# Input loads moved to the scalar queue, scatter spread over four PSUM banks, row adds split in two, and output stored per token tile with a store inside the overflow loop

A Trainium2 kernel in raw Bass, reviewed for correctness before it was run.

## The reference

~~~python
import math
import jax, jax.numpy as jnp
from jax import lax
import numpy as np
D_MODEL = 1024
BATCH = 1
SEQ = 256
DEPTH = 2
N_MIXERS = 3
NORM_EPS = 1e-6
ROPE_THETA = 500000.0
NEG_INF = -1e30
POS_OFFSET_MAX = 4096
DILATED_PAIRS = ((128, 1), (512, 4), (2048, 16))
A_GROUPS = len(DILATED_PAIRS)
A_HEAD_DIM = 128
A_HEADS = D_MODEL // A_HEAD_DIM
ROT_DIM = A_HEAD_DIM // 4
B_HEAD_DIM = 64
B_HEADS = D_MODEL // B_HEAD_DIM
B_DECAY_LORA = 64
B_ICLR_LORA = 64
B_GATE_LORA = 128
B_N_MU = 8
B_DECAY_SCALE = math.exp(-0.5)
B_GN_EPS = 64e-5
C_HEADS = D_MODEL // 64
C_Q_LORA = 384
C_KV_LORA = 128
C_NOPE = 64
C_ROPE = ROT_DIM
C_V = 64
Q_BLOCK = 128
D_FF = 2816
N_EXPERTS = 8
TOP_K = 2
D_FF_EXPERT = 3584
kernel_name = "hybrid_dilated_rwkv7_mla_moe_encoder"
def _count_layers(m, period):
    return (DEPTH - m + period - 1) // period
def rms_norm(x, g, eps=NORM_EPS):
    xf = x.astype(jnp.float32)
    y = xf * lax.rsqrt(jnp.mean(xf * xf, axis=-1, keepdims=True) + eps)
    return (y * g.astype(jnp.float32)).astype(x.dtype)
def rope_tables(positions, rot):
    inv_freq = ROPE_THETA ** (-jnp.arange(0, rot, 2, dtype=jnp.float32) / rot)
    ang = positions.astype(jnp.float32)[..., None] * inv_freq
    return jnp.cos(ang), jnp.sin(ang)
def apply_rope(x, cos, sin):
    half = cos.shape[-1]
    bshape = cos.shape[:2] + (1,) * (x.ndim - 3) + (half,)
    c = cos.reshape(bshape)
    s = sin.reshape(bshape)
    xr = x[..., :2 * half].astype(jnp.float32)
    x1, x2 = xr[..., :half], xr[..., half:]
    rot = jnp.concatenate([x1 * c - x2 * s, x2 * c + x1 * s], axis=-1).astype(x.dtype)
    return jnp.concatenate([rot, x[..., 2 * half:]], axis=-1)
def swiglu(h, w13, w2):
    gate, up = jnp.split(h @ w13, 2, axis=-1)
    return (jax.nn.silu(gate) * up) @ w2
def banded_attention(q, k, v, half):
    lead = q.shape[:-2]
    L, hd = q.shape[-2:]
    blk = half
    nb = -(-L // blk)
    lp = nb * blk
    nl = len(lead)
    qb = jnp.pad(q.astype(jnp.float32), [(0, 0)] * nl + [(0, lp - L), (0, 0)]).reshape(lead + (nb, blk, hd))
    def windows(t):
        tb = jnp.pad(t.astype(jnp.float32), [(0, 0)] * nl + [(blk, lp - L + blk), (0, 0)])
        tb = tb.reshape(lead + (nb + 2, blk, hd))
        return jnp.concatenate([tb[..., 0:nb, :, :], tb[..., 1:nb + 1, :, :], tb[..., 2:nb + 2, :, :]], axis=-2)
    kw = windows(k)
    vw = windows(v)
    qi = np.arange(nb)[:, None, None] * blk + np.arange(blk)[None, :, None]
    kj = (np.arange(nb)[:, None, None] - 1) * blk + np.arange(3 * blk)[None, None, :]
    mask = (np.abs(qi - kj) <= half) & (kj >= 0) & (kj < L)
    s = jnp.einsum('...nqd,...nkd->...nqk', qb, kw) * (hd ** -0.5)
    s = jnp.where(mask, s, NEG_INF)
    m = jnp.max(s, axis=-1, keepdims=True)
    p = jnp.exp(s - m)
    l = jnp.sum(p, axis=-1, keepdims=True)
    o = jnp.einsum('...nqk,...nkd->...nqd', p, vw) / l
    lse = (m + jnp.log(l))[..., 0]
    o = o.reshape(lead + (lp, hd))[..., :L, :]
    lse = lse.reshape(lead + (lp,))[..., :L]
    return o, lse
def dilated_attention(h, wqkv, qk_norm, wo, cos, sin):
    B, S, _ = h.shape
    qkv = (h @ wqkv).reshape(B, S, 3, A_GROUPS, A_HEADS, A_HEAD_DIM)
    q = apply_rope(rms_norm(qkv[:, :, 0], qk_norm[0][:, None, :]), cos, sin)
    k = apply_rope(rms_norm(qkv[:, :, 1], qk_norm[1][:, None, :]), cos, sin)
    v = qkv[:, :, 2]
    outs, lses = [], []
    for g, (window, dil) in enumerate(DILATED_PAIRS):
        half = window // (2 * dil)
        L = S // dil
        def to_sub(t):
            return t[:, :, g].reshape(B, L, dil, A_HEADS, A_HEAD_DIM).transpose(0, 2, 3, 1, 4)
        o, lse = banded_attention(to_sub(q), to_sub(k), to_sub(v), half)
        outs.append(o.transpose(0, 3, 1, 2, 4).reshape(B, S, A_HEADS, A_HEAD_DIM))
        lses.append(lse.transpose(0, 3, 1, 2).reshape(B, S, A_HEADS))
    alpha = jax.nn.softmax(jnp.stack(lses), axis=0)
    o = jnp.einsum('gbsh,gbshd->bshd', alpha, jnp.stack(outs))
    return o.reshape(B, S, A_HEADS * A_HEAD_DIM).astype(h.dtype) @ wo
def wkv_scan(r, w, k, v, a, b, reverse):
    B, S, H, N = r.shape
    def step(state, inp):
        r_t, w_t, k_t, v_t, a_t, b_t = inp
        sa = jnp.einsum('bhvk,bhk->bhv', state, a_t)
        state = state * w_t[:, :, None, :] + sa[..., None] * b_t[:, :, None, :] + v_t[..., None] * k_t[:, :, None, :]
        return state, jnp.einsum('bhvk,bhk->bhv', state, r_t)
    xs = tuple(jnp.moveaxis(t, 1, 0) for t in (r, w, k, v, a, b))
    _, ys = lax.scan(step, jnp.zeros((B, H, N, N), jnp.float32), xs, reverse=reverse)
    return jnp.moveaxis(ys, 0, 1)
def _heads(t):
    return t.reshape(t.shape[:-1] + (B_HEADS, B_HEAD_DIM))
def rwkv7_bidirectional(h, mu, w_rkv, w0, w1, w2, a0, a1, a2, g1, g2, k_k, k_a, r_k, ln_x, wo):
    B, S, D = h.shape
    f32 = jnp.float32
    zero = jnp.zeros_like(h[:, :1])
    d_f = jnp.concatenate([zero, h[:, :-1]], axis=1) - h
    d_b = jnp.concatenate([h[:, 1:], zero], axis=1) - h
    d_c = 0.5 * (d_f + d_b)
    shared = h[None] + d_c[None] * mu[:4, None, None, :]
    r, k, v = jnp.einsum('nbsd,nde->nbse', shared[:3], w_rkv)
    g = jax.nn.sigmoid(shared[3] @ g1) @ g2
    dirs = jnp.stack([d_f, d_b])
    x_w = h[None] + dirs * mu[4:6, None, None, :]
    x_a = h[None] + dirs * mu[6:8, None, None, :]
    z = w0[:, None, None, :] + jnp.einsum('nbsr,nrd->nbsd', jnp.tanh(jnp.einsum('nbsd,ndr->nbsr', x_w, w1)), w2)
    decay = _heads(jnp.exp(-B_DECAY_SCALE * jax.nn.sigmoid(z.astype(f32))))
    a = _heads(jax.nn.sigmoid((a0[:, None, None, :] + jnp.einsum('nbsr,nrd->nbsd', jnp.einsum('nbsd,ndr->nbsr', x_a, a1), a2)).astype(f32)))
    rf = _heads(r.astype(f32))
    kf = _heads(k.astype(f32))
    vf = _heads(v.astype(f32))
    kk = kf * _heads(k_k.astype(f32))
    kk = kk / jnp.maximum(jnp.sqrt(jnp.sum(kk * kk, axis=-1, keepdims=True)), 1e-12)
    k_dir = kf[None] * (1.0 + (a - 1.0) * _heads(k_a.astype(f32)))
    y_f = wkv_scan(rf, decay[0], k_dir[0], vf, -kk, kk * a[0], reverse=False)
    y_b = wkv_scan(rf, decay[1], k_dir[1], vf, -kk, kk * a[1], reverse=True)
    y = y_f + y_b
    mean = jnp.mean(y, axis=-1, keepdims=True)
    var = jnp.mean(jnp.square(y - mean), axis=-1, keepdims=True)
    y = ((y - mean) * lax.rsqrt(var + B_GN_EPS)).reshape(B, S, D) * ln_x[0].astype(f32) + ln_x[1].astype(f32)
    bonus = jnp.sum(rf[None] * k_dir * _heads(r_k.astype(f32)), axis=(0, -1))[..., None] * vf
    out = (y + bonus.reshape(B, S, D)) * g.astype(f32)
    return out.astype(h.dtype) @ wo
def dense_attention(q, k, v):
    B, S, H, dk = q.shape
    nb = S // Q_BLOCK
    scale = dk ** -0.5
    qb = q.astype(jnp.float32).reshape(B, nb, Q_BLOCK, H, dk).transpose(1, 0, 3, 2, 4)
    kt = k.astype(jnp.float32).transpose(0, 2, 1, 3)
    vt = v.astype(jnp.float32).transpose(0, 2, 1, 3)
    def block(qblk):
        p = jax.nn.softmax(jnp.einsum('bhqd,bhkd->bhqk', qblk, kt) * scale, axis=-1)
        return jnp.einsum('bhqk,bhkd->bhqd', p, vt)
    o = lax.map(block, qb)
    return o.transpose(1, 0, 3, 2, 4).reshape(B, S, H, v.shape[-1])
def mla(h, wa, qa_norm, kva_norm, wq_b, wkv_b, qk_norm, wo, cos, sin):
    B, S, _ = h.shape
    lat = h @ wa
    q_lat, kv_lat, k_rope = jnp.split(lat, [C_Q_LORA, C_Q_LORA + C_KV_LORA], axis=-1)
    q = (rms_norm(q_lat, qa_norm) @ wq_b).reshape(B, S, C_HEADS, C_ROPE + C_NOPE)
    kv = (rms_norm(kv_lat, kva_norm) @ wkv_b).reshape(B, S, C_HEADS, C_NOPE + C_V)
    k_nope, v = kv[..., :C_NOPE], kv[..., C_NOPE:]
    k = jnp.concatenate([jnp.broadcast_to(k_rope[:, :, None, :], (B, S, C_HEADS, C_ROPE)), k_nope], axis=-1)
    q = apply_rope(rms_norm(q, qk_norm[0]), cos, sin)
    k = apply_rope(rms_norm(k, qk_norm[1]), cos, sin)
    o = dense_attention(q, k, v)
    return o.reshape(B, S, C_HEADS * C_V).astype(h.dtype) @ wo
def moe_swiglu(h, router, w13, w2):
    B, S, D = h.shape
    t = h.reshape(B * S, D)
    logits = (t @ router).astype(jnp.float32)
    top_val, top_idx = lax.top_k(logits, TOP_K)
    gate = jax.nn.softmax(top_val, axis=-1)
    combine = jnp.einsum('tk,tke->te', gate, jax.nn.one_hot(top_idx, N_EXPERTS, dtype=jnp.float32))
    out = jnp.zeros_like(t)
    for e in range(N_EXPERTS):
        out = out + combine[:, e:e + 1].astype(t.dtype) * swiglu(t, w13[e], w2[e])
    return out.reshape(B, S, D)
def setup_inputs(seed: int = 0) -> dict:
    key = jax.random.key(seed)
    keys = iter(jax.random.split(key, 64))
    f32 = jnp.float32
    D = D_MODEL
    def nrm(shape, scale):
        return jax.random.normal(next(keys), shape, f32) * scale
    def gain(shape):
        return 1.0 + nrm(shape, 0.02)
    n_a = _count_layers(0, N_MIXERS)
    n_b = _count_layers(1, N_MIXERS)
    n_c = _count_layers(2, N_MIXERS)
    n_dense = _count_layers(0, 2)
    n_moe = _count_layers(1, 2)
    a_width = A_GROUPS * A_HEADS * A_HEAD_DIM
    x = nrm((BATCH, SEQ, D), 1.0)
    positions = jnp.arange(SEQ, dtype=jnp.int32)[None, :] + jax.random.randint(next(keys), (BATCH, 1), 0, POS_OFFSET_MAX, dtype=jnp.int32)
    return {
        "x": x,
        "positions": positions,
        "ln_mix": gain((DEPTH, D)),
        "ln_ffn": gain((DEPTH, D)),
        "a_wqkv": nrm((n_a, D, 3 * a_width), D ** -0.5),
        "a_qk_norm": gain((n_a, 2, A_GROUPS, A_HEAD_DIM)),
        "a_wo": nrm((n_a, A_HEADS * A_HEAD_DIM, D), (A_HEADS * A_HEAD_DIM) ** -0.5),
        "b_mu": jax.random.uniform(next(keys), (n_b, B_N_MU, D), f32),
        "b_wrkv": nrm((n_b, 3, D, D), D ** -0.5),
        "b_w0": nrm((n_b, 2, D), 1.0),
        "b_w1": nrm((n_b, 2, D, B_DECAY_LORA), D ** -0.5),
        "b_w2": nrm((n_b, 2, B_DECAY_LORA, D), B_DECAY_LORA ** -0.5),
        "b_a0": nrm((n_b, 2, D), 0.5),
        "b_a1": nrm((n_b, 2, D, B_ICLR_LORA), D ** -0.5),
        "b_a2": nrm((n_b, 2, B_ICLR_LORA, D), 0.5 * B_ICLR_LORA ** -0.5),
        "b_g1": nrm((n_b, D, B_GATE_LORA), D ** -0.5),
        "b_g2": nrm((n_b, B_GATE_LORA, D), B_GATE_LORA ** -0.5),
        "b_kk": 0.85 + nrm((n_b, D), 0.05),
        "b_ka": 1.0 + nrm((n_b, D), 0.05),
        "b_rk": nrm((n_b, D), 0.1),
        "b_lnx": jnp.stack([gain((n_b, D)), nrm((n_b, D), 0.02)], axis=1),
        "b_wo": nrm((n_b, D, D), D ** -0.5),
        "c_wa": nrm((n_c, D, C_Q_LORA + C_KV_LORA + C_ROPE), D ** -0.5),
        "c_qa_norm": gain((n_c, C_Q_LORA)),
        "c_kva_norm": gain((n_c, C_KV_LORA)),
        "c_wq_b": nrm((n_c, C_Q_LORA, C_HEADS * (C_ROPE + C_NOPE)), C_Q_LORA ** -0.5),
        "c_wkv_b": nrm((n_c, C_KV_LORA, C_HEADS * (C_NOPE + C_V)), C_KV_LORA ** -0.5),
        "c_qk_norm": gain((n_c, 2, C_ROPE + C_NOPE)),
        "c_wo": nrm((n_c, C_HEADS * C_V, D), (C_HEADS * C_V) ** -0.5),
        "f_w13": nrm((n_dense, D, 2 * D_FF), D ** -0.5),
        "f_w2": nrm((n_dense, D_FF, D), D_FF ** -0.5),
        "m_router": nrm((n_moe, D, N_EXPERTS), D ** -0.5),
        "m_w13": nrm((n_moe, N_EXPERTS, D, 2 * D_FF_EXPERT), D ** -0.5),
        "m_w2": nrm((n_moe, N_EXPERTS, D_FF_EXPERT, D), D_FF_EXPERT ** -0.5),
    }
def reference(x, positions, ln_mix, ln_ffn, a_wqkv, a_qk_norm, a_wo, b_mu, b_wrkv, b_w0, b_w1, b_w2, b_a0, b_a1, b_a2, b_g1, b_g2, b_kk, b_ka, b_rk, b_lnx, b_wo, c_wa, c_qa_norm, c_kva_norm, c_wq_b, c_wkv_b, c_qk_norm, c_wo, f_w13, f_w2, m_router, m_w13, m_w2):
    cos, sin = rope_tables(positions, ROT_DIM)
    for i in range(DEPTH):
        j = i // N_MIXERS
        kind = i % N_MIXERS
        h = rms_norm(x, ln_mix[i])
        if kind == 0:
            y = dilated_attention(h, a_wqkv[j], a_qk_norm[j], a_wo[j], cos, sin)
        elif kind == 1:
            y = rwkv7_bidirectional(h, b_mu[j], b_wrkv[j], b_w0[j], b_w1[j], b_w2[j], b_a0[j], b_a1[j], b_a2[j], b_g1[j], b_g2[j], b_kk[j], b_ka[j], b_rk[j], b_lnx[j], b_wo[j])
        else:
            y = mla(h, c_wa[j], c_qa_norm[j], c_kva_norm[j], c_wq_b[j], c_wkv_b[j], c_qk_norm[j], c_wo[j], cos, sin)
        x = x + y
        h = rms_norm(x, ln_ffn[i])
        f = i // 2
        if i % 2 == 0:
            x = x + swiglu(h, f_w13[f], f_w2[f])
        else:
            x = x + moe_swiglu(h, m_router[f], m_w13[f], m_w2[f])
    return x
_drawn_inputs = setup_inputs
def setup_inputs(seed=0):
    import zlib
    import numpy as np
    out = dict(_drawn_inputs(seed))
    spreads = {}
    factors = {}
    for name, (base, spread) in spreads.items():
        noise = np.random.default_rng([zlib.crc32(name.encode()), seed]).standard_normal(out[name].shape)
        drawn = base * np.exp(spread * noise) if base else spread * noise
        out[name] = __import__('jax').numpy.asarray(drawn.astype(out[name].dtype))
    for name, factor in factors.items():
        out[name] = (out[name] * factor).astype(out[name].dtype)
    return out
~~~

## The kernel before

This version passed the check below.

Parts that the change does not touch are left out, as marked.

~~~python
import math
from contextlib import ExitStack
import numpy as np
import concourse.bass as bass
from concourse import mybir
F32 = mybir.dt.float32
I32 = mybir.dt.int32
U32 = mybir.dt.uint32
ALU = mybir.AluOpType
ACT = mybir.ActivationFunctionType
AX = mybir.AxisListType.X
P = 128
D = 1024
S = 256
T = S // P
KB = D // P
EPS = 1e-6
NEG = -1e30
GROUPS = 3
HEAD = 128
ROT = 32
HG = 2
FF = 2816
FFE = 3584
EXPERTS = 8
RH = 64
RQ = 256
NQ = D // RQ
RHD = D // RH
COLS = (slice(0, RH), slice(RH, P))
QUADS = tuple(slice(32 * a, 32 * a + 32) for a in range(4))
LORA = 64
GN_EPS = 64e-5
DECAY = math.exp(-0.5)
BLK = 16
SLOT = 4096
UPS = 3 * (FFE // 512)
R = 6
U_QKV = 18
U_AWO = 2
U_FF = 17
U_RKV = 6
U_BWO = 2
U_DENSE = U_QKV + U_AWO + U_FF + U_RKV + U_BWO
U_EXPERT = 21
GE = FFE // 256
CAP = 96
OVER = 5
C_ID = 0
C_FREQ = C_ID + P
C_TRI = C_FREQ + 16
C_TIE = C_TRI + 8 * P
C_HALF = C_TIE + 64
C_ROW = C_HALF + 2
C_CEN = C_ROW + P
C_ALL = C_CEN + 4 * P
# ... lines 57 to 109 left out
def build(nc, x_in, pos_in, const_in, mask_in, vec_in, rows_in, qk_rows, qk_cols, wqkv, awo, wrkv, w0, w1, w2, a0, a1, a2,
          g1, g2, bwo, fw13, fw2, router, mw13, mw2, out):
    ctx = ExitStack()
    with ctx:
        arena = ctx.enter_context(nc.sbuf_tensor("arena", [P, 53200], F32))
        ps = ctx.enter_context(nc.psum_tensor("ps", [P, 8, 512], F32))
        def sem(name):
            return ctx.enter_context(nc.semaphore(name))
# ... lines 118 to 211 left out
        MIXES = ((0, d_c, mx[:, 0]), (4, d_f, mx[:, 1]), (6, d_f, d_f), (5, d_b, features(1)), (7, d_b, d_b), (3, d_c, features(2)),
# ... lines 213 to 215 left out
        GT = m.take(16, P)
# ... lines 217 to 272 left out
        SETS = ((0, 0), (0, 1), (1, 1), (1, 0))
# ... lines 274 to 281 left out
        in_x = [sem("in_x0"), sem("in_x1")]
        in_const, in_vec, in_small, in_mask, out_done = sem("in_ident"), sem("in_vec"), sem("in_small"), sem("in_mask"), sem("out_done")
        dve_step, act_step, pool_step = sem("dve_step"), sem("act_step"), sem("pool_step")
        rms_ss, rms_ms, rms_rt, rms_xn, rms_tp, rms_h = (sem("rms_" + n) for n in ("ss", "ms", "rt", "xn", "tp", "h"))
        tables, qkgain = sem("tables"), sem("qkgain")
        proj_ready, proj_taken = sem("proj_ready"), sem("proj_taken")
        sq_ready, ms_ready, rt_ready, qn_ready, rope_ready = (sem(n) for n in ("sq_ready", "ms_ready", "rt_ready", "qn_ready", "rope_ready"))
        qkT_ps, qkT_sb = sem("qkT_ps"), sem("qkT_sb")
        sc_ps, masked, maxed, prob_rdy, pT_ps, pT_sb, o_ps, o_sb = (sem(n) for n in ("sc_ps", "masked", "maxed", "prob_rdy", "pT_ps", "pT_sb", "o_ps", "o_sb"))
        oT_ps, oT_sb = sem("oT_ps"), sem("oT_sb")
        wo_ps, x_done = sem("wo_ps"), sem("x_done")
        gu_ps, sg_sb, hid_sb, dn_ps, dn_taken = (sem(n) for n in ("gu_ps", "sg_sb", "hid_sb", "dn_ps", "dn_taken"))
        lg_ps, lg_sb, lg_ex = (sem(n) for n in ("lg_ps", "lg_sb", "lg_ex"))
        chosen_ok, place_ps, over_ok = (sem(n) for n in ("chosen_ok", "place_ps", "over_ok"))
        pick_ok, pickT_ps, pickT_sb, picked_ps, picked_sb = (sem(n) for n in ("pick_ok", "pickT_ps", "pickT_sb", "picked_ps", "picked_sb"))
        up_ps, sge_sb, hide_sb, rows_turned, hidT_sb, down_ps, y_sb, back_ps, back_sb = (
            sem(n) for n in ("up_ps", "sge_sb", "hide_sb", "rows_turned", "hidT_sb", "down_ps", "result_sb", "back_ps", "back_sb"))
        experts_done = sem("experts_done")
        in_lora, d_ready, mix_ready, mix_ps, mix_sb, ones_ok = (sem(n) for n in ("in_lora", "d_ready", "mix_ready", "mix_ps", "mix_sb", "ones_ok"))
        rkv_ps, rkv_sb = sem("rkv_ps"), sem("rkv_sb")
        head_done = sem("head_done")
        gate_ps, gn_ms, gn_rt, db_ready = (sem(n) for n in ("gate_ps", "gn_ms", "gn_rt", "db_ready"))
        in_par = sem("in_par")
        in_rowA = [sem("in_rowA0"), sem("in_rowA1")]
        in_rowB = [sem("in_rowB0"), sem("in_rowB1")]
        class Pair:
            def __init__(self, name):
                self.ps, self.sb = sem(name + "_ps"), sem(name + "_sb")
        def chain(q, late, d):
            return q * 4 + late * 2 + d + 1
# ... lines 312 to 322 left out
        in_router = sem("in_router")
        xg_zero, xg_in, xe_in, yd_out, ya_in = (sem(n) for n in ("xg_zero", "xg_in", "xe_in", "yd_out", "ya_in"))
        to_ok, from_ok, added = sem("to_rows_ok"), sem("from_rows_ok"), sem("added")
        xg = nc.dram_tensor("xg", (EXPERTS * CAP + 2 * S, D), F32).ap()
        yd = nc.dram_tensor("yd", ((EXPERTS - 1) * CAP + 1, D), F32).ap()
# ... lines 328 to 353 left out
        H_DONE = (8, 24, 40, 56)
# ... lines 355 to 364 left out
        def wait_free_e(sp, u, i):
# ... lines 366 to 374 left out
            for t, per in per_turn.items():
                if s is t:
                    sp.wait_ge(s, i * per + (n - back * per))
        over_plan = expert_plan(0)
        over_uses = [len([v for v in range(U_EXPERT) if v % R == r]) for r in range(R)]
        uses = [len([u for u in range(MOE0 + EXPERTS * U_EXPERT) if u % R == r]) for r in range(R)]
        @block.sync
        def _(sp):
# ... lines 383 to 391 left out
                    s = unit(u).rearrange("p (k n) -> p k n", n=512)
                    halves(u, (s[:, :, 0:256], s[:, :, 256:512]), w13)
                else:
                    n = rows // P
                    s = unit(u)[:, 0:n * D].rearrange("p (k n) -> p k n", n=D)
                    halves(u, (s[:, 0:n // 2], s[:, n // 2:n]), (wd[:, 0:n // 2], wd[:, n // 2:n]))
            def wait_free(u):
                if u >= R:
                    s, n = free[u - R]
                    sp.wait_ge(s, n)
            for t in range(T):
                sp.dma_start(x[:, t, :], x_in[t * P:(t + 1) * P, :]).then_inc(in_x[t], 16)
            sp.dma_start(const[:, 0:C_TRI], const_in[:, 0:C_TRI]).then_inc(in_const, 16)
            sp.dma_start(vec, vec_in).then_inc(in_vec, 16)
            sp.dma_start(pos_i, pos_in).then_inc(in_small, 16)
            sp.dma_start(qkc, qk_cols).then_inc(in_small, 16)
            sp.dma_start(qkr, qk_rows.partition_broadcast(P)).then_inc(in_small, 16)
            for u in range(U_QKV):
                if u == 6:
                    sp.dma_start(const[:, C_TRI:C_ALL], const_in[:, C_TRI:C_ALL]).then_inc(in_mask, 16)
                    sp.dma_start(amask.rearrange("p t n -> p (t n)"), mask_in).then_inc(in_mask, 16)
                hg, g, kind = u // 9, u % 9 // 3, u % 3
                col = (kind * GROUPS + g) * D + hg * 512
                wait_free(u)
                square(u, wqkv[:, col:col + 512])
            for n in range(U_AWO):
                wait_free(U_QKV + n)
                square(U_QKV + n, awo[:, n * 512:(n + 1) * 512])
            f13 = fw13.rearrange("(k p) n -> p k n", p=P)
# ... lines 421 to 453 left out
            xd = nc.dram_tensor("xd", (16, 8, BLK, BLK), F32).ap()
            td = nc.dram_tensor("td", (16, 8, BLK, BLK), F32).ap()
            def key_rows(q):
                sp.dma_start(rowsA[q % 2], rows_in[0:3, q * RQ:(q + 1) * RQ].partition_broadcast(P)).then_inc(in_rowA[q % 2], 16)
            def gate_params(q):
                sp.dma_start(par_g[q % 2], g2[:, q * RQ:(q + 1) * RQ]).then_inc(in_rowB[q % 2], 16)
                sp.dma_start(rowsB[q % 2], rows_in[3:5, q * RQ:(q + 1) * RQ].partition_broadcast(P)).then_inc(in_rowB[q % 2], 16)
            def diagonal_blocks(q):
                sp.wait_ge(X.sb, 4 * (q + 1))
# ... lines 463 to 513 left out
            def next_rows(item, i):
                e, at = item[0], plans[item[0]].index(item[1:])
                if at == 10 and not (isinstance(i, int) and i * 2 + e == EXPERTS - 1):
                    sp.wait_ge(picked_sb, (i * 2 + e + 1) * 2)
                    sp.dma_start(xe[0:CAP], xg[bass.ds((i * 2 + e + 1) * CAP, CAP), :]).then_inc(xe_in, 16)
# ... lines 519 to 523 left out
                if item[3] == plans[0][9][2]:
                    sp.wait_ge(xg_in, 64)
                next_rows(item, 0)
            for i in range(1, EXPERTS // 2 - 1):
                for item in plan_e:
                    wait_free_e(sp, item[3], i)
                    expert_unit(item, i)
                    next_rows(item, i)
            for item in plan_e:
                wait_free_e(sp, item[3], EXPERTS // 2 - 1)
                expert_unit(item, EXPERTS // 2 - 1)
                next_rows(item, EXPERTS // 2 - 1)
            sp.wait_ge(over_ok, 1)
            many = sp.value_load(over_i[0:1, 0:1], min_val=0, max_val=OVER)
            with sp.Fori(0, OVER) as j:
                with sp.If(j < many):
                    e = sp.value_load(over_i[0:1, bass.ds(j + (OVER + 1), 1)], min_val=0, max_val=EXPERTS - 1)
                    sp.wait_ge(down_ps, j * (GE // 2) + EXPERTS * GE // 2)
                    freed = [(up_ps, 3 * (n // 2) + 3) if kind == "up" else (down_ps, n + 1) for kind, n, _ in over_plan]
                    for kind, n, u in over_plan:
                        if u >= R:
                            s, c = freed[u - R]
                            per = UPS if s is up_ps else GE // 2
                            sp.wait_ge(s, j * per + (EXPERTS * per + c))
                        tiled_unit(u, (mw13 if kind == "up" else mw2)[bass.ds(e, 1), n])
            sp.wait_ge(experts_done, 1)
            sp.dma_start(out.rearrange("(t p) n -> p t n", p=P), x).then_inc(out_done, 16)
            sp.wait_ge(out_done, 16)
        @block.tensor
        def _(pe):
            mm = pe.matmul
            def run(o, pairs, **kw):
                for n, (a, b) in enumerate(pairs):
                    last = mm(o, a, b, start=(n == 0), stop=(n == len(pairs) - 1))
                return last
            def by_halves(o, pairs):
                for n, (a, b) in enumerate(pairs):
                    for c in COLS:
                        last = mm(o[c], a[:, c], b, start=(n == 0), stop=(n == len(pairs) - 1))
                return last
# ... lines 564 to 578 left out
            def out_projection(n0, u0, srcT, ready, before_last):
# ... lines 580 to 582 left out
                for t in range(T):
                    for n in range(2):
                        if (t, n) == (1, 1):
                            before_last()
                        w = unit(u0 + n).rearrange("p (k n) -> p k n", n=512)
                        run(ps[:, 2 * n + t, :], [(srcT[:, k, t * P:(t + 1) * P], w[:, k, :]) for k in range(KB)]).then_inc(wo_ps, 1)
            def ff_units(plan, src, h0, taken, last_rows, before_last):
                gu0 = off_gu = 0
# ... lines 591 to 626 left out
                for t in range(T):
                    for h in range(2):
# ... lines 629 to 633 left out
                        last.then_inc(dn_ps, 1)
            pe.wait_ge(in_const, 16)
            rms_transposes(0, attn, 0, 0)
            rms_transposes(0, attn, 1, 0)
            for hg in range(HG):
# ... lines 639 to 666 left out
                def scores(j):
# ... lines 668 to 673 left out
                    run(ps[:, bank, S:S + P], [(qT[:, 1, h, q], kT[:, 1, h, q])])
                    run(ps[:, bank, S + P:512], [(qT[:, 2, h, q], kT[:, 2, h, q])]).then_inc(sc_ps, 1)
                scores(0)
                scores(1)
# ... lines 678 to 712 left out
            for j in range(5):
# ... lines 714 to 717 left out
                pe.wait_ge(mix_ready, (j + 2) * KB)
                run(ps[0:m_rows, j % 2, 0:S], [(w[:, k, :], MIXES[j + 1][2][:, k, :]) for k in range(KB)]).then_inc(mix_ps, 1)
            def project(c):
                j, n, t = c // 4, c // 2 % 2, c % 2
# ... lines 722 to 724 left out
                w = unit(RKV0 + 2 * j + n).rearrange("p (k n) -> p k n", n=512)
                run(ps[:, 6 + c % 2, :], [(MIXES[5 + j][2][:, k, t * P:(t + 1) * P], w[:, k, :]) for k in range(KB)]).then_inc(rkv_ps, 1)
            project(4)
            pe.wait_ge(mix_sb, 5)
# ... lines 729 to 823 left out
            def chain_of(q, late):
                turn = [16 * late]
                def four(done, of, by, width=P, rows=slice(0, P)):
                    bank = 5 + turn[0] % 3
                    turn[0] += 1
# ... lines 829 to 1024 left out
            for t in range(T):
                last = run(ps[:, 4, t * EXPERTS:(t + 1) * EXPERTS], [(hT[:, k, t * P:(t + 1) * P], rw[:, k, :]) for k in range(KB)])
            last.then_inc(lg_ps, 1)
            pe.wait_ge(chosen_ok, 1)
            run(ps[:, 5, 0:EXPERTS], [(tri(US), chosen[:, 0, :])])
            run(ps[:, 5, EXPERTS:2 * EXPERTS], [(tri(US), chosen[:, 1, :]), (ones, chosen[:, 0, :])])
            run(ps[:, 5, 2 * EXPERTS:3 * EXPERTS], [(ones, chosen[:, 0, :]), (ones, chosen[:, 1, :])]).then_inc(place_ps, 1)
            def pick_transposes(c, b, chosen):
                pe.wait_ge(pick_ok, chosen * 2)
                for t in range(T):
                    last = pe.transpose(ps[:, 4, t * P:(t + 1) * P], pick[:, b, t, :], ident)
                last.then_inc(pickT_ps, 1)
            def gather_half(b, half, width, back=None):
                if half and back is not None:
                    pe.wait_ge(pickT_sb, back)
                for k in range(4):
                    f = (4 * half + k) * P
                    last = run(ps[:, (7, 4)[half], k * P:k * P + width], [(xn[:, t, f:f + P], pick[:, b, t, 0:width]) for t in range(T)])
                last.then_inc(picked_ps, 1)
            def scatter(n, b, back, width):
                pe.wait_ge(y_sb, n * 2 + 4)
                pe.wait_ge(pickT_sb, back)
                for k in range(4):
                    t, h = k // 2, k % 2
                    if k >= 2:
                        pe.wait_ge(back_sb, back * 4 + (k - 5))
                    run(ps[:, (4, 7)[k % 2], :], [(pickT[0:width, b, t, :], yb[0:width, h * 512:(h + 1) * 512])]).then_inc(back_ps, 1)
            def expert(n, c, b, plan, landed, before_last=None):
                def down_halves(g, w, first, end):
                    for k in range(4):
                        for a, r in enumerate(COLS):
                            last = mm(ps[r, 5, :], hidT[:, g % 2, k, 0:64], w[:, k, a * 512:(a + 1) * 512],
                                      start=(first and k == 0), stop=(end and k == 3), skip_group_check=True)
                    return last
                def down_quarters(g, w, first, end):
                    for k in range(4):
                        for a, r in enumerate(QUADS):
                            last = mm(ps[r, 6, 0:256], hidT[:, g % 2, k, 64:CAP], w[:, k, a * 256:(a + 1) * 256],
                                      start=(first and k == 0), stop=(end and k == 3), skip_group_check=True)
                    return last
                pe.wait_ge(picked_sb, c * 2)
                pair = []
                for kind, g, u in plan:
                    if kind == "down" and g == GE // 2 - 1 and before_last:
                        before_last()
                    landed(u)
# ... lines 1071 to 1104 left out
            def one_expert(n, e, i, before_last=None):
                expert(n, n + 1, e, plans[e], lambda u: arrived(pe, u, i * (2 * U_EXPERT // R)), before_last)
            for i in range(EXPERTS // 2 - 1):
                for e in range(2):
# ... lines 1109 to 1115 left out
            with pe.Fori(0, OVER) as j:
                with pe.If(j < many):
                    def landed(u):
                        pe.wait_ge(slot_full[u % R], j * (32 * over_uses[u % R]) + 32 * (uses[u % R] + u // R + 1))
                    n = j + EXPERTS
                    pe.wait_ge(back_sb, j * 4 + 4)
                    pick_transposes(n + 1, 0, j + 3)
                    gather_half(0, 0, CAP)
                    gather_half(0, 1, CAP, j + 2)
                    expert(n, n + 1, 0, over_plan, landed)
                    scatter(n, 0, j + 2, CAP)
        @block.scalar
        def _(act):
            steps = Steps(act, act_step)
            def rms_squares(n, junk, added=None):
                for t in range(T):
                    if added:
                        act.wait_ge(added[0][t] if isinstance(added[0], list) else added[0], added[1 + t])
                    if t:
                        act.wait_ge(rms_ss, n * T + t)
                    act.activation(junk, x[:, t, :], ACT.Square, accum_out=stat[:, 4 * n + t:4 * n + t + 1]).then_inc(rms_ss, 1)
            def ff_gates(groups, gu0, off):
                for c in range(gu0, gu0 + 2 * groups):
                    act.wait_ge(gu_ps, off + (c + 1))
                    if not (isinstance(off, int) and c < 2):
                        act.wait_ge(hid_sb, off + (c - 1))
                    act.activation(sg[:, c % 2, :], ps[:, c % 4, 0:S], ACT.Silu).then_inc(sg_sb, 1)
# ... lines 1143 to 1147 left out
            for hg in range(HG):
                def move(j):
                    kind, g, t = j // 2 % 3, j // 6, j % 2
                    if kind < 2:
                        c = hg * 12 + g * 4 + j % 6
                        act.wait_ge(qkT_ps, c + 1)
                        act.activation((qT, kT)[kind][:, g, :, t * P:(t + 1) * P],
                                       ps[:, 2 + c % 2, :].rearrange("p (h n) -> p h n", h=4), ACT.Copy,
                                       scale=qkc[:, kind * 3 + g:kind * 3 + g + 1]).then_inc(qkT_sb, 1)
                for j in range(18):
                    c = hg * 18 + j
# ... lines 1159 to 1244 left out
            def head_turn(q):
                nq = q + 1 if q + 1 < NQ else None
                at = [0]
                def out_of(s, late, d, dst, width=P):
                    bank = 5 + at[0] % 3
                    at[0] += 1
                    if s:
                        act.wait_ge(s.ps, chain(q, late, d))
                        act.activation(dst.rearrange("p a b -> p (a b)"), ps[:, bank, 0:4 * width], ACT.Copy).then_inc(s.sb, 1)
                if nq:
                    gates_out(nq, 0)
# ... lines 1256 to 1334 left out
            def pickT_out(c, b):
                act.wait_ge(pickT_ps, c)
                act.activation(pickT[:, b].rearrange("p t n -> p (t n)"), ps[:, 4, 0:S], ACT.Copy).then_inc(pickT_sb, 1)
            def expert(n, stored, before_last=None):
                for j in range(UPS):
                    p = j // 3
# ... lines 1341 to 1347 left out
                act.wait_ge(down_ps, n * (GE // 2) + GE // 2)
                act.wait_ge(yd_out, stored)
                for a, r in enumerate(COLS):
                    last = act.activation(yb[0:RH, a * 512:(a + 1) * 512], ps[r, 5, :], ACT.Copy)
                last.then_inc(y_sb, 1)
            def store(n):
                act.wait_ge(y_sb, n * 2 + 4)
                act.dma_start(yd[bass.ds(n * CAP, CAP), :], yb[0:CAP]).then_inc(yd_out, 16)
            act.wait_ge(xg_zero, EXPERTS * 16)
            act.dma_start(yd[(EXPERTS - 1) * CAP:, :].rearrange("o (a n) -> (o a) n", n=P), zero[0:KB, :]).then_inc(yd_out, 16)
# ... lines 1358 to 1372 left out
        def _(dve):
# ... lines 1374 to 1383 left out
            def rms_rest(n, xn, gain, dst):
                for t in range(T):
                    rms_scale(n, t, xn)
                for b in range(4):
                    dve.wait_ge(rms_tp, 8 * n + 4 + b + 1)
                    for f in range(2):
                        k = 2 * b + f
                        o = dst[:, k, :].rearrange("p (r q l) -> p l q r", r=4, q=4)
                        src = ps[:, b, f * S:(f + 1) * S].rearrange("p (l q r) -> p l q r", q=4, r=4)
                        dve.tensor_scalar(o, src, vec[:, gain * KB + k:gain * KB + k + 1], None, ALU.mult).then_inc(rms_h, 1)
            def rms_scale(n, t, xn):
                dve.wait_ge(rms_ss, n * T + t + 1)
# ... lines 1396 to 1399 left out
            def rms_gain(n, t, gain, dst, bank0):
                for b in range(4):
                    dve.wait_ge(rms_tp, 8 * n + 4 * t + b + 1)
                    for f in range(2):
                        k = 2 * b + f
                        dve.tensor_scalar(dst[:, k, t * P:(t + 1) * P], ps[:, bank0 + b, f * S + t * P:f * S + (t + 1) * P],
                                          vec[:, gain * KB + k:gain * KB + k + 1], None, ALU.mult).then_inc(rms_h, 1)
            def add_and_norm(n, add, xn, gain, dst, bank0):
                add(0, 0)
# ... lines 1409 to 1425 left out
            for t in range(T):
                dve.wait_ge(in_x[t], 16)
            dve.wait_ge(in_vec, 16)
            rms_rest(0, attn, 0, hT)
            dve.wait_ge(in_small, 48)
            dve.wait_ge(in_const, 16)
            dve.memset(qkc[0:ROT, :], 1.0).then_inc(qkgain, 1)
            posf, turns = ang[:, 3, :, 0], ang[:, 0]
            link(dve.tensor_copy(posf, pos_i))
# ... lines 1435 to 1447 left out
            PI = 3.1415925
# ... lines 1449 to 1502 left out
            for half in range(2):
# ... lines 1504 to 1510 left out
                for k in range(4 * half, 4 * half + 4):
                    dve.scalar_tensor_tensor(MIXES[0][2][:, k, :], d_c[:, k, :], vec[:, 32 + k:33 + k], hR[:, k, :], ALU.mult, ALU.add).then_inc(mix_ready, 1)
            dve.tensor_tensor(d_f[:, :, 1:S], hR[:, :, 0:S - 1], hR[:, :, 1:S], ALU.subtract).then_inc(d_ready, 1)
            dve.tensor_scalar(d_f[:, :, 0:1], hR[:, :, 0:1], -1.0, None, ALU.mult).then_inc(d_ready, 1)
# ... lines 1515 to 1574 left out
            def pairings_out(q, i):
# ... lines 1576 to 1578 left out
                dve.wait_ge(br.ps, at_set(q, i))
                dve.tensor_tensor(by_pair(gm1[i]), back, over_pairs((UI, LI)[d]), ALU.mult).then_inc(br.sb, 1)
                dve.wait_ge(gm.ps, at_set(q, i))
                dve.tensor_tensor(by_pair(gm23[i % 2][0]), kar[:, :, :, 0, :], over_pairs((US, LS)[d]), ALU.mult).then_inc(gm.sb, 1)
# ... lines 1583 to 1598 left out
            def head_turn(q):
# ... lines 1600 to 1602 left out
                def step(s, n, late, d, dst, src):
                    width = P if late else RH
                    dve.wait_ge(s.ps, chain(q, late, d))
                    dve.tensor_tensor(dst.rearrange("p a b -> p (a b)"), bank(n)[:, 0:4 * width], src.rearrange("p a b -> p (a b)"), ALU.add).then_inc(s.sb, 1)
                def step_u(n, late, d, a):
                    width, r = P if late else RH, (slice(RH, P), slice(0, RH))[d]
                    a = a.rearrange("p a b -> p (a b)")[r]
                    dve.wait_ge(z5.ps, chain(q, late, d))
                    dve.tensor_tensor(a, ps[r, 5 + n % 3, 0:4 * width], a, ALU.add).then_inc(z5.sb, 1)
                def chain_step(s, n, late):
                    for d in range(2):
# ... lines 1614 to 1732 left out
            dve.memset(comb, 0.0)
            dve.memset(yb[:, 0:512], 0.0).then_inc(y_sb, 1)
            dve.memset(yb[:, 512:D], 0.0).then_inc(y_sb, 1)
            link(dve.memset(place, 4.0 * S))
            top = stat[:, 40:42]
# ... lines 1738 to 1749 left out
            def overflow_list():
# ... lines 1751 to 1765 left out
                link(dve.tensor_tensor(over_f[:, n + 1:2 * n + 1], over_f[:, n + 1:2 * n + 1], over_f[:, 1:n + 1], ALU.add))
                dve.tensor_copy(over_i, over_f).then_inc(over_ok, 1)
            def choose(b, where, used=None):
                if used is not None:
                    dve.wait_ge(picked_ps, used)
                for t in range(T):
                    dve.tensor_scalar(pick[:, b, t, :], const[:, C_ROW:C_ROW + P], where(t), None, ALU.is_equal).then_inc(pick_ok, 1)
            def gain_of(half, width):
                return vec[:, 3 * KB + 4 * half:3 * KB + 4 * half + 4].unsqueeze(2).broadcast_to([P, 4, width])
            def picked_out(c, b, width):
                for half, bank in ((0, 7), (1, 4)):
                    dve.wait_ge(picked_ps, c * 2 + (half - 1))
                    dve.tensor_tensor(picked[:, b, 4 * half:4 * half + 4, 0:width], ps[:, bank, :].rearrange("p (k n) -> p k n", k=4)[:, :, 0:width],
                                      gain_of(half, width), ALU.mult).then_inc(picked_sb, 1)
            def next_picked(n, b, half):
                if half == 0:
                    dve.wait_ge(xe_in, n * 16 + 16)
                ks = slice(4 * half, 4 * half + 4)
                rows = xe[:, 512 * half:512 * half + 512].rearrange("p (k j f) -> p k j f", j=4, f=32)
                for i in range(CAP // 32):
                    for j in range(4):
                        last = dve.transpose(picked[j * 32:(j + 1) * 32, b, ks, i * 32:(i + 1) * 32], rows[i * 32:(i + 1) * 32, :, j, :])
                last.then_inc(rows_turned, 1)
                dve.wait_ge(rows_turned, n * 2 + (half + 1))
                dve.tensor_tensor(picked[:, b, ks, 0:CAP], picked[:, b, ks, 0:CAP], gain_of(half, CAP), ALU.mult).then_inc(picked_sb, 1)
            def add_back(c, weight):
                for n in range(4):
                    t, h = n // 2, n % 2
                    cols = slice(h * 512, (h + 1) * 512)
                    dve.wait_ge(back_ps, c * 4 + (n - 3))
                    dve.scalar_tensor_tensor(x[:, t, cols], ps[:, (4, 7)[n % 2], :], weight(t), x[:, t, cols], ALU.mult, ALU.add).then_inc(back_sb, 1)
            def first_turned(pair):
                for i in range(2):
                    q = RH + 32 * i
                    src = hid_e[q:q + 32, pair % 2, 0:2, :].rearrange("p a (f j c) -> p a f j c", j=4, c=32)
                    for j in range(4):
                        o = hidT[32 * j:32 * j + 32, pair % 2].rearrange("p (a f) n -> p a f n", f=2)
                        dve.transpose(o[:, :, :, 32 * i:32 * i + 32], src[:, :, :, j, :])
            def last_turned(pair):
                last = None
                for a in range(2):
                    q = RH + 32 * a
                    src = hid_e[q:q + 32, pair % 2, 2, :].rearrange("p (f j c) -> p f j c", j=4, c=32)
                    for j in range(4):
                        o = hidT[32 * j:32 * j + 32, pair % 2].rearrange("p (a f) n -> p a f n", f=2)
                        last = dve.transpose(o[:, a, :, 64:CAP], src[:, :, j, :])
                return last
            def expert(n, stored, at_second=None, next_b=None):
                for j in range(UPS):
                    p = j // 3
                    bank = (2 * p % 4, (2 * p + 1) % 4, (7, 4)[p % 2])[j % 3]
                    dve.wait_ge(sge_sb, n * UPS + (j + 1))
                    dve.tensor_tensor(hid_e[RH:P, p % 2, j % 3, :], sg_e[RH:P, j % 2, :], ps[RH:P, bank, 0:256], ALU.mult).then_inc(hide_sb, 1)
                    if j % 3 == 1:
                        dve.wait_ge(hide_sb, n * UPS + (j + 1))
                        if p >= 2:
                            dve.wait_ge(down_ps, n * (GE // 2) + (p - 1))
                        first_turned(p)
                    if j % 3 == 2:
                        dve.wait_ge(hide_sb, n * UPS + (j + 1))
                        last_turned(p).then_inc(hidT_sb, 1)
                    if j == 2 and at_second:
                        at_second()
                    if j in (11, 14) and next_b is not None:
                        next_picked(n, next_b, (j - 11) // 3)
                dve.wait_ge(down_ps, n * (GE // 2) + GE // 2)
                dve.wait_ge(yd_out, stored)
                for a, r in enumerate(QUADS):
                    last = dve.tensor_copy(yb[RH:CAP, a * 256:(a + 1) * 256], ps[r, 6, 0:256])
                last.then_inc(y_sb, 1)
            def addresses():
                row = const[:, C_ROW:C_ROW + P]
                link(dve.tensor_tensor(cmp_a.rearrange("p a b c -> p (a b c)"), ident, row, ALU.mult))
                link(dve.tensor_reduce(part_no, cmp_a.rearrange("p a b c -> p (a b c)"), AX, ALU.add))
                for k in range(2):
# ... lines 1841 to 1847 left out
            def two_rows(count, trash, dst, done):
# ... lines 1849 to 1851 left out
                link(dve.tensor_scalar(twice[:, 1], twice[:, 0], -8192.0, 8192.0, ALU.mult, ALU.add))
                link(dve.tensor_tensor(twice[:, 1], twice[:, 1], best[:, 1], ALU.add))
                link(dve.tensor_tensor(share[:, 0], best[:, 0], trash(0), ALU.min))
                link(dve.tensor_tensor(share[:, 1], twice[:, 1], trash(1), ALU.min))
                dve.tensor_copy(dst, share).then_inc(done, 1)
            def shares():
                for k, rows in ((0, rows_lo), (1, rows_hi)):
                    n = EXPERTS - 1
                    link(dve.tensor_tensor(missing[:, :, 0:n], rows[:, :, 0:n], best[:, k].unsqueeze(2).broadcast_to([P, T, n]), ALU.is_equal))
                    link(dve.tensor_tensor(missing[:, :, 0:n], missing[:, :, 0:n], comb[:, :, 1:n + 1], ALU.mult))
                    link(dve.tensor_reduce(share[:, k], missing[:, :, 0:n], AX, ALU.add))
                link(dve.tensor_tensor(share[:, 1], share[:, 1], twice[:, 0], ALU.mult))
            def add_rows():
                for k in range(2):
                    dve.wait_ge(ya_in, 64)
                    for t in range(T):
                        dve.scalar_tensor_tensor(x[:, t, :], ya[:, k, t, :], share[:, k, t:t + 1], x[:, t, :], ALU.mult, ALU.add).then_inc(added, 1)
                    dve.wait_ge(added, 2 * k + 2)
            choose(0, lambda t: place[:, t, 0:1])
            picked_out(1, 0, CAP)
            addresses()
            two_rows(EXPERTS, lambda k: spare[:, k], to_rows, to_ok)
            dve.wait_ge(to_ok, 1)
            link(dve.memset(spare, float((EXPERTS - 1) * CAP)))
            two_rows(EXPERTS - 1, lambda k: spare[:, k], from_rows, from_ok)
            dve.wait_ge(from_ok, 1)
            shares()
            overflow_list()
            for i in range(EXPERTS // 2 - 1):
                for e in range(2):
                    n = i * 2 + e
                    expert(n, n * 16 + 16, None, 1 - e)
            expert(EXPERTS - 2, (EXPERTS - 2) * 16 + 16, None, 1)
            choose(1, lambda t: place[:, t, EXPERTS - 1:EXPERTS])
            expert(EXPERTS - 1, EXPERTS * 16, add_rows)
            add_back(1, lambda t: comb[:, t, EXPERTS:EXPERTS + 1])
            many = dve.value_load(over_i[0:1, 0:1], min_val=0, max_val=OVER)
            with dve.Fori(0, OVER) as j:
                with dve.If(j < many):
                    e = dve.value_load(over_i[0:1, bass.ds(j + 1, 1)], min_val=0, max_val=2 * EXPERTS - 1)
                    choose(0, lambda t: place2[:, t, bass.ds(e, 1)], j * 2 + 2)
                    picked_out(j + 2, 0, CAP)
                    expert(j + EXPERTS, EXPERTS * 16)
                    add_back(j + 2, lambda t: comb[:, t, bass.ds(e + 1, 1)])
            dve.memset(over_f, 0.0).then_inc(experts_done, 1)
        @block.gpsimd
        def _(pool):
            n_step = 0
            def link(ins):
                nonlocal n_step
                n_step += 1
                ins.then_inc(pool_step, 1)
                pool.wait_ge(pool_step, n_step)
            def rms_power(n):
                for t in range(T):
                    pool.wait_ge(rms_ms, n * T + t + 1)
                    c = 4 * n + t
# ... lines 1909 to 1911 left out
            pool.wait_ge(tables, 5)
            pool.wait_ge(in_small, 48)
            for hg in range(HG):
                for j in range(18):
# ... lines 1916 to 1922 left out
                    def along(r):
                        return r.unsqueeze(1).broadcast_to([P, 4, r.shape[-1]])
                    link(pool.tensor_tensor(a, q, along(qkr[:, kind * 3 + g, :]), ALU.mult))
                    pool.tensor_tensor(b1, a, along(cs[:, 0, t, :]), ALU.mult)
                    pool.tensor_tensor(b2[:, :, 0:16], a[:, :, 16:32], along(cs[:, 1, t, 0:16]), ALU.mult)
# ... lines 1928 to 2036 left out
            for k in range(2):
                for t in range(T):
                    pool.indirect_dma_start(out=ya[:, k, t, :], out_offset=None,
                                            in_=yd, in_offset=bass.IndirectOffsetOnAxis(ap=from_rows[:, k, t:t + 1], axis=0)).then_inc(ya_in, 16)
def kernel(**inputs):
    import concourse.bacc as bacc
# ... lines 2043 to 2065 left out
    args = [nc.dram_tensor(n, v.shape, mybir.dt.from_np(v.dtype), kind="ExternalInput").ap() for n, v in given.items()]
    out = nc.dram_tensor("out", (S, D), F32, kind="ExternalOutput").ap()
# ... lines 2068 to 2071 left out
~~~

## The change

The change shortens the head and the tail of the kernel. The small constant loads are issued from the scalar engine, so the sync queue starts on activations and weights at once. At the end, the last expert's scatter writes four separate PSUM banks and no longer waits for banks to drain, and the gathered rows are added to `x` in two pieces deeper inside the last expert. Each half of `x` is stored as soon as its add is done, and an overflow trip, which is rarely taken, stores the result again.

~~~diff
--- before.py
+++ after.py
@@ -295,9 +295,8 @@
         chosen_ok, place_ps, over_ok = (sem(n) for n in ("chosen_ok", "place_ps", "over_ok"))
         pick_ok, pickT_ps, pickT_sb, picked_ps, picked_sb = (sem(n) for n in ("pick_ok", "pickT_ps", "pickT_sb", "picked_ps", "picked_sb"))
         up_ps, sge_sb, hide_sb, rows_turned, hidT_sb, down_ps, y_sb, back_ps, back_sb = (
             sem(n) for n in ("up_ps", "sge_sb", "hide_sb", "rows_turned", "hidT_sb", "down_ps", "result_sb", "back_ps", "back_sb"))
-        experts_done = sem("experts_done")
         in_lora, d_ready, mix_ready, mix_ps, mix_sb, ones_ok = (sem(n) for n in ("in_lora", "d_ready", "mix_ready", "mix_ps", "mix_sb", "ones_ok"))
         rkv_ps, rkv_sb = sem("rkv_ps"), sem("rkv_sb")
         head_done = sem("head_done")
         gate_ps, gn_ms, gn_rt, db_ready = (sem(n) for n in ("gate_ps", "gn_ms", "gn_rt", "db_ready"))
@@ -400,13 +399,8 @@
                     s, n = free[u - R]
                     sp.wait_ge(s, n)
             for t in range(T):
                 sp.dma_start(x[:, t, :], x_in[t * P:(t + 1) * P, :]).then_inc(in_x[t], 16)
-            sp.dma_start(const[:, 0:C_TRI], const_in[:, 0:C_TRI]).then_inc(in_const, 16)
-            sp.dma_start(vec, vec_in).then_inc(in_vec, 16)
-            sp.dma_start(pos_i, pos_in).then_inc(in_small, 16)
-            sp.dma_start(qkc, qk_cols).then_inc(in_small, 16)
-            sp.dma_start(qkr, qk_rows.partition_broadcast(P)).then_inc(in_small, 16)
             for u in range(U_QKV):
                 if u == 6:
                     sp.dma_start(const[:, C_TRI:C_ALL], const_in[:, C_TRI:C_ALL]).then_inc(in_mask, 16)
                     sp.dma_start(amask.rearrange("p t n -> p (t n)"), mask_in).then_inc(in_mask, 16)
@@ -532,24 +526,29 @@
             for item in plan_e:
                 wait_free_e(sp, item[3], EXPERTS // 2 - 1)
                 expert_unit(item, EXPERTS // 2 - 1)
                 next_rows(item, EXPERTS // 2 - 1)
+            for t in range(T):
+                sp.wait_ge(back_sb, 2 * t + 2)
+                sp.dma_start(out[t * P:(t + 1) * P, :], x[:, t, :]).then_inc(out_done, 16)
             sp.wait_ge(over_ok, 1)
             many = sp.value_load(over_i[0:1, 0:1], min_val=0, max_val=OVER)
             with sp.Fori(0, OVER) as j:
                 with sp.If(j < many):
                     e = sp.value_load(over_i[0:1, bass.ds(j + (OVER + 1), 1)], min_val=0, max_val=EXPERTS - 1)
                     sp.wait_ge(down_ps, j * (GE // 2) + EXPERTS * GE // 2)
+                    sp.wait_ge(out_done, j * 32 + 32)
                     freed = [(up_ps, 3 * (n // 2) + 3) if kind == "up" else (down_ps, n + 1) for kind, n, _ in over_plan]
                     for kind, n, u in over_plan:
                         if u >= R:
                             s, c = freed[u - R]
                             per = UPS if s is up_ps else GE // 2
                             sp.wait_ge(s, j * per + (EXPERTS * per + c))
                         tiled_unit(u, (mw13 if kind == "up" else mw2)[bass.ds(e, 1), n])
-            sp.wait_ge(experts_done, 1)
-            sp.dma_start(out.rearrange("(t p) n -> p t n", p=P), x).then_inc(out_done, 16)
-            sp.wait_ge(out_done, 16)
+                    for t in range(T):
+                        sp.wait_ge(back_sb, j * 4 + (2 * t + 6))
+                        sp.dma_start(out[t * P:(t + 1) * P, :], x[:, t, :]).then_inc(out_done, 16)
+            sp.wait_ge(out_done, 32)
         @block.tensor
         def _(pe):
             mm = pe.matmul
             def run(o, pairs, **kw):
@@ -1045,11 +1044,9 @@
                 pe.wait_ge(y_sb, n * 2 + 4)
                 pe.wait_ge(pickT_sb, back)
                 for k in range(4):
                     t, h = k // 2, k % 2
-                    if k >= 2:
-                        pe.wait_ge(back_sb, back * 4 + (k - 5))
-                    run(ps[:, (4, 7)[k % 2], :], [(pickT[0:width, b, t, :], yb[0:width, h * 512:(h + 1) * 512])]).then_inc(back_ps, 1)
+                    run(ps[:, (4, 7, 0, 1)[k], :], [(pickT[0:width, b, t, :], yb[0:width, h * 512:(h + 1) * 512])]).then_inc(back_ps, 1)
             def expert(n, c, b, plan, landed, before_last=None):
                 def down_halves(g, w, first, end):
                     for k in range(4):
                         for a, r in enumerate(COLS):
@@ -1125,8 +1122,13 @@
                     expert(n, n + 1, 0, over_plan, landed)
                     scatter(n, 0, j + 2, CAP)
         @block.scalar
         def _(act):
+            act.dma_start(vec, vec_in).then_inc(in_vec, 16)
+            act.dma_start(const[:, 0:C_TRI], const_in[:, 0:C_TRI]).then_inc(in_const, 16)
+            act.dma_start(pos_i, pos_in).then_inc(in_small, 16)
+            act.dma_start(qkc, qk_cols).then_inc(in_small, 16)
+            act.dma_start(qkr, qk_rows.partition_broadcast(P)).then_inc(in_small, 16)
             steps = Steps(act, act_step)
             def rms_squares(n, junk, added=None):
                 for t in range(T):
                     if added:
@@ -1792,9 +1794,9 @@
                 for n in range(4):
                     t, h = n // 2, n % 2
                     cols = slice(h * 512, (h + 1) * 512)
                     dve.wait_ge(back_ps, c * 4 + (n - 3))
-                    dve.scalar_tensor_tensor(x[:, t, cols], ps[:, (4, 7)[n % 2], :], weight(t), x[:, t, cols], ALU.mult, ALU.add).then_inc(back_sb, 1)
+                    dve.scalar_tensor_tensor(x[:, t, cols], ps[:, (4, 7, 0, 1)[n], :], weight(t), x[:, t, cols], ALU.mult, ALU.add).then_inc(back_sb, 1)
             def first_turned(pair):
                 for i in range(2):
                     q = RH + 32 * i
                     src = hid_e[q:q + 32, pair % 2, 0:2, :].rearrange("p a (f j c) -> p a f j c", j=4, c=32)
@@ -1809,9 +1811,9 @@
                     for j in range(4):
                         o = hidT[32 * j:32 * j + 32, pair % 2].rearrange("p (a f) n -> p a f n", f=2)
                         last = dve.transpose(o[:, a, :, 64:CAP], src[:, :, j, :])
                 return last
-            def expert(n, stored, at_second=None, next_b=None):
+            def expert(n, stored, add_rows=None, next_b=None):
                 for j in range(UPS):
                     p = j // 3
                     bank = (2 * p % 4, (2 * p + 1) % 4, (7, 4)[p % 2])[j % 3]
                     dve.wait_ge(sge_sb, n * UPS + (j + 1))
@@ -1823,10 +1825,10 @@
                         first_turned(p)
                     if j % 3 == 2:
                         dve.wait_ge(hide_sb, n * UPS + (j + 1))
                         last_turned(p).then_inc(hidT_sb, 1)
-                    if j == 2 and at_second:
-                        at_second()
+                    if j in (8, 11) and add_rows is not None:
+                        add_rows((j - 8) // 3)
                     if j in (11, 14) and next_b is not None:
                         next_picked(n, next_b, (j - 11) // 3)
                 dve.wait_ge(down_ps, n * (GE // 2) + GE // 2)
                 dve.wait_ge(yd_out, stored)
@@ -1860,14 +1862,16 @@
                     link(dve.tensor_tensor(missing[:, :, 0:n], rows[:, :, 0:n], best[:, k].unsqueeze(2).broadcast_to([P, T, n]), ALU.is_equal))
                     link(dve.tensor_tensor(missing[:, :, 0:n], missing[:, :, 0:n], comb[:, :, 1:n + 1], ALU.mult))
                     link(dve.tensor_reduce(share[:, k], missing[:, :, 0:n], AX, ALU.add))
                 link(dve.tensor_tensor(share[:, 1], share[:, 1], twice[:, 0], ALU.mult))
-            def add_rows():
-                for k in range(2):
-                    dve.wait_ge(ya_in, 64)
-                    for t in range(T):
-                        dve.scalar_tensor_tensor(x[:, t, :], ya[:, k, t, :], share[:, k, t:t + 1], x[:, t, :], ALU.mult, ALU.add).then_inc(added, 1)
-                    dve.wait_ge(added, 2 * k + 2)
+            def add_rows(k):
+                dve.wait_ge(ya_in, 64)
+                if k:
+                    dve.wait_ge(added, 2 * k)
+                for t in range(T):
+                    dve.scalar_tensor_tensor(x[:, t, :], ya[:, k, t, :], share[:, k, t:t + 1], x[:, t, :], ALU.mult, ALU.add).then_inc(added, 1)
+                if k:
+                    dve.wait_ge(added, 4)
             choose(0, lambda t: place[:, t, 0:1])
             picked_out(1, 0, CAP)
             addresses()
             two_rows(EXPERTS, lambda k: spare[:, k], to_rows, to_ok)
@@ -1892,9 +1896,10 @@
                     choose(0, lambda t: place2[:, t, bass.ds(e, 1)], j * 2 + 2)
                     picked_out(j + 2, 0, CAP)
                     expert(j + EXPERTS, EXPERTS * 16)
                     add_back(j + 2, lambda t: comb[:, t, bass.ds(e + 1, 1)])
-            dve.memset(over_f, 0.0).then_inc(experts_done, 1)
+                    dve.wait_ge(out_done, j * 32 + 64)
+                    dve.memset(over_f, 0.0)
         @block.gpsimd
         def _(pool):
             n_step = 0
             def link(ins):
~~~

## The check

The check is the build for the chip, then a run in the instruction-level simulator with its race detector on. The run must end, and the outputs must be finite and agree with the reference within bounds. The ways it can end:

A. it passes
B. a data race: two accesses to the same memory (SBUF, PSUM or DRAM) that nothing orders, a PSUM bank conflict among them
C. a semaphore race: a wait that different increments can meet, or an increment or clear that is not ordered with a wait and can change what the wait sees
D. deadlock or hang: instructions wait on each other for ever, whether the build finds the cycle, the simulator stops, or the run times out
E. NaN or inf turns up in an output or on the way
F. wrong values: finite, but they differ from the reference by more than the check allows
G. a read of memory that was never written or still holds another tile's data, or an access out of bounds
H. the build refuses the kernel: no space, an operand or instruction that the hardware rules do not allow, or a check of the builder such as low-precision accumulation
I. the chip stops the program with an error

## The review, before the run

**Scatter banks (riskiest edit).** The `back_sb` waits are gone, and the four products go to banks `(4, 7, 0, 1)[k]`. Banks 0 and 1 belong to the up projections: with `bank = (2 * p % 4, (2 * p + 1) % 4, (7, 4)[p % 2])`, p = 6 ends on 0, 1 and 7, and p = 5 on 2, 3 and 4.
- Scatter first waits `y_sb >= n * 2 + 4`. There are two increments from the memsets and two per expert, one from ACT and one from DVE, each after that engine's last read of the up banks. For n = 7 the wait is 18, which is the full count, so neither engine can still be reading.
- Bank 4 also holds the pick transposes; `pe.wait_ge(pickT_sb, back)` still guards it.
- The next writer of 0, 1, 4 or 7 is an overflow trip, which begins with `pe.wait_ge(back_sb, j * 4 + 4)`, so all four adds have been read out.
- `add_back` reads the same tuple in the same order, with `back_ps` waits 1 to 4 for c = 1. PE and DVE are never on one bank together.

**Output stores against `x`.** The first `add_back` takes `back_sb` to 4; SP waits 2 and then 4, matching n = 0,1 for t = 0 and n = 2,3 for t = 1. The store of `x[:, 0, :]` overlaps only writes to `x[:, 1, :]`. SP has issued every weight load of the eight experts before it blocks here, so there is no cycle.

**Overflow trips.** Trip j raises `back_sb` from 4j+4 to 4j+8, and SP waits 4j+6 and 4j+8.
- `out_done` is 32 after the first pair and gains 32 per trip. SP waits `j * 32 + 32` before loading that trip's weights.
- DVE's next write of `x` therefore follows the earlier store through out_done, SP, slot load, PE, ACT and DVE. The same wait orders the two DRAM writes of `out`.
- The final `sp.wait_ge(out_done, 32)` is too small when trips ran. DVE covers the rest with `dve.wait_ge(out_done, j * 32 + 64)`, which is 64 for j = 0, the full count.
- `memset(over_f)` inside the loop touches the float list; the loop's loads read `over_i`. Separate storage is assumed, since the allocation is not shown. With no overflow it never runs.

**Shared semaphore.** Two stores share `out_done`, but every wait, except the final SP wait when trips ran, asks for the total of all stores issued so far, so partial completions cannot meet it. The next pair is issued only after the previous pair is waited for.

**`add_rows` split.** It is called at j = 8 and j = 11 with k = 0 and 1, both below UPS = 21.
- `ya_in` still needs all four gathers (64).
- k = 1 waits `added >= 2` before touching `x` again and 4 afterwards, so `add_back` reads finished values.
- Blocking DVE at j = 8 cannot deadlock: the old code blocked at j = 2 on the same event, so that event does not need later DVE work.
- The parameter shadows the function name harmlessly, and the call passes the function.

**Input loads on ACT.** The tiles, sources, semaphores and counts are the same: in_vec 16, in_const 16, in_small 48. The shown consumers wait on those semaphores rather than on SP order. The DMA page of the Trainium skill allows plain copies from ACT as well as SP, and this kernel already stores `yd` from ACT.

**Layouts.** `out[t * P:(t + 1) * P, :]` from `x[:, t, :]` mirrors the input load. The removed `experts_done` has no use left in the visible code. Arithmetic and its order on `x` are unchanged.

**Least trust:** banks 0 and 1 in the scatter, because the up-projection waits are partly hidden; after that, the hidden aliasing of `ya` and `over_f`. The `y_sb` and `back_sb` counts close the bank question on the visible lines.

Chances: A 0.87, B 0.05, C 0.02, D 0.02, E 0.005, F 0.015, G 0.01, H 0.01, I 0.00.
Forecast: A.

## The result

The version passed the check. It also gave the right result on a Trainium2 chip.

## Which parts matter

Each of these was run through the same check:

- the change without its part at lines 299 to 408 (from `experts_done = sem("experts_done")`) of the kernel before: failed with a data race ("RaceCondition: Single-core race (core 0) / WRITE(arena) without proper synchronization with prior op WRITE(arena) that updates in_ident to 16, but this WRITE only waited on in_ident >= 0. Both are SDMA packets (numbered per (queue, engine) ring, over the whole run, in the order their producers registered them): prior is packets on HWDGE queue of Activation (qActDynamicHW) engines 0,1,2,3,4,5,6,7,8,9,10,11,12,13,14,15 (#1 on engine 0); current is packets on HWDGE queue of SP (qSPDynamicHW) engines 0,1,2,3,4,5,6,7,8,9,10,11,12,13,14,15 (#2 on engine 0): di")
- the change without its part at lines 1129 to 1796 (from `steps = Steps(act, act_step)`) of the kernel before: deadlocked ("DeadlockException: Deadlock detected! / simulate(): machine quiescent with 9 timeline(s) still parked — deadlock: /   core 0 I-10844: parked on SemWait { wait: SyncWait { sync_type: semaphore, id: 122, ant_name: Some("tables"), wait_mode: sem_ge_imm, wait_value: Some(1), wait_reg: None }, receive_overhead_ns: 8 }")

## Why

The version holds because each wait that was dropped or moved is replaced by a separate bank, a full count or a chain of waits. The runs decide one area. The rest rests on reading and on the pass.

**The moved loads.** Each small load must be issued exactly once. With the part at lines 299 to 408 left out, SP still issued the loads that the scalar queue now issues too. The check reported a race between two `WRITE(arena)`, one on the Activation queue and one on SP. The semaphore it names, `in_ident`, is `in_const`, so both were the load of `const[:, 0:C_TRI]`.

With the part at lines 1129 to 1796 left out, neither queue issued them, and the run deadlocked. In code order DVE reaches `dve.wait_ge(in_vec, 16)` first, then `in_small` and `in_const`, and only then its position work. PE starts at `pe.wait_ge(in_const, 16)`. None of these can be met. The message names one parked waiter, on `tables >= 1`. The lines that raise `tables` are left out, so that link is inferred.

With both parts in, `in_vec` and `in_const` reach 16. `in_small` reaches 48, the full total of its three loads. SP's remaining load of `const`, `const[:, C_TRI:C_ALL]`, covers other columns.

**Scatter banks.** For the last expert, n = 7, p = 6 puts j = 18, 19, 20 on banks 0, 1 and 7. p = 5 ends on bank 4. Before each product DVE waits `sge_sb`. At j = 20 it waits `hide_sb` for all 21 products, so its reads of those banks have finished before it goes on.

PE then waits `y_sb >= n * 2 + 4`, which is 18: two from the memsets and sixteen from eight experts. That is the full count. Bank 4 also carries the pick transposes, and `pe.wait_ge(pickT_sb, back)` follows. With four banks no product overwrites an earlier one, so the old `back_sb` waits have nothing left to guard.

`add_back` must use the same tuple `(4, 7, 0, 1)`. With the old `(4, 7)[n % 2]` its third and fourth adds would read the first two products again. The second partial run restored that old line too, but it stopped long before, so this slip was not run alone.

**Row adds.** The second call waits `added >= 2` before it writes `x` again and `added >= 4` afterwards. `add_back` therefore starts from finished rows. Without the last wait, `add_back` would follow the second pair of row adds with no wait on their semaphore `added`, leaving only waits on later instructions; not run.

**Output stores.** The last expert raises `back_sb` from 0 to 4. SP waits 2, then 4. Each wait covers both column halves of the token tile being stored. The store of tile 0 overlaps only adds into tile 1.

**Overflow trips.** Trip j waits `out_done >= j * 32 + 32` before its weight loads. That is every store issued so far, so partial completions of two stores cannot meet it. DVE's next write of `x` comes after those weights through slot, PE and ACT. The wait also orders the next store to `out` after the earlier one. `dve.wait_ge(out_done, j * 32 + 64)` covers what the final `sp.wait_ge(out_done, 32)` does not.

**Not settled.** Nothing printed shows whether any overflow trip ran, so that path may be supported by reading alone. The storage of `over_f` beside `over_i` and the ACT lines that read the up banks are left out. The scatter, row-add and store edits were not taken out one at a time.

## On a chip

The version also gave the right result on a Trainium2 chip, so the path that input takes is covered beyond the simulator. The PSUM page of the Trainium skill says two engines on one bank and quadrant at once raise an error and can return wrong data; the semaphore waits in the code, rather than timing, keep PE and DVE apart there. Nothing shown says whether the chip run took an overflow trip.

## The review in hindsight

The forecast was right. The deciding step was the bank count: p = 6 ends on 0, 1 and 7, p = 5 on 2, 3 and 4, and `y_sb` is at its full count of 18 when the last expert's scatter starts. The overflow arithmetic for `back_sb` and `out_done` holds as well, including the remark that the final SP wait is too small by itself and that DVE's wait makes up for it.

One argument could have been tighter. For the up banks the review relied on `y_sb` coming "after that engine's last read of the up banks", which is engine order. The visible `hide_sb` wait at j = 20 is a completion wait and closes the DVE side more firmly.

The load move was checked by comparing tiles, sources, semaphores and counts. The review did not spell out that the removal on SP and the addition on the scalar queue are one edit in two places, which is what both partial runs show.

## What to carry to other kernels

When a DMA moves from one engine's queue to another, check that it is issued exactly once: issued by both with nothing ordering the two, it races with itself although the bytes are identical; issued by neither, the engines that wait on its semaphore hang. Treat the removal and the addition as one edit, and confirm that each semaphore still ends at the total its waiters ask for. When two DMAs share a semaphore, wait for the sum of all issued so far and check that any further one is issued on it only after those counted have been waited for, since the DMA page of the Trainium skill says an intermediate value does not tell which bytes have landed.
